# A change to a kernel

A Trainium2 kernel in Tile. Each change is traced through the code before it is run; then its result is given, and at the end why.

## The inputs

From the reference program:

~~~python
D_MODEL = 1024
BATCH = 1
SEQ = 2048
DEPTH = 1
N_HEADS = 16
HEAD_DIM = D_MODEL // N_HEADS
N_MIXERS = 2
CHUNK = 64
LEFT_CHUNKS = 8
BAND = (LEFT_CHUNKS + 1) * CHUNK
REL_CLIP = 128
N_REL = (CHUNK - 1) + REL_CLIP + 1
Q_BLOCK = 128
D_FF = int(math.ceil(D_MODEL * 8 / 3 / 256) * 256)
N_A_LAYERS = (DEPTH + N_MIXERS - 1) // N_MIXERS
RMS_EPS = 1e-6
kernel_name = "hybrid_chunkattn_stickbreak_trunk"
_drawn_inputs = setup_inputs
def setup_inputs(seed: int = 0) -> dict:
    key = jax.random.key(seed)
    ks = jax.random.split(key, 12)
    d, f = D_MODEL, D_FF
    nrm = lambda k, shape, fan: jax.random.normal(k, shape, jnp.float32) * (fan ** -0.5)
    gain = lambda k: 1.0 + 0.02 * jax.random.normal(k, (DEPTH, d), jnp.float32)
    return {
        "x": jax.random.normal(ks[0], (BATCH, SEQ, d), jnp.float32),
        "g_pre_mix": gain(ks[1]),
        "g_post_mix": gain(ks[2]),
        "w_qkv": nrm(ks[3], (DEPTH, d, 3 * d), d),
        "w_o": nrm(ks[4], (DEPTH, d, d), d),
        "rel_bias": 0.5 * jax.random.normal(ks[5], (N_A_LAYERS, N_HEADS, N_REL), jnp.float32),
        "g_pre_ffn": gain(ks[6]),
        "g_post_ffn": gain(ks[7]),
        "w_gate": nrm(ks[8], (DEPTH, d, f), d),
        "w_up": nrm(ks[9], (DEPTH, d, f), d),
        "w_down": nrm(ks[10], (DEPTH, f, d), f),
    }
def setup_inputs(seed=0):
    import zlib
    import numpy as np
    out = dict(_drawn_inputs(seed))
    spreads = {}
    factors = {'g_post_mix': 3.414, 'g_pre_ffn': 3.305, 'g_post_ffn': 4.957}
    for name, (base, spread) in spreads.items():
        noise = np.random.default_rng([zlib.crc32(name.encode()), seed]).standard_normal(out[name].shape)
        drawn = base * np.exp(spread * noise) if base else spread * noise
        out[name] = __import__('jax').numpy.asarray(drawn.astype(out[name].dtype))
    for name, factor in factors.items():
        out[name] = (out[name] * factor).astype(out[name].dtype)
    return out
~~~

## The kernel

This version passes the check below.

~~~python
from contextlib import ExitStack
import concourse.bass as bass
import concourse.tile as tile
from concourse import mybir
from concourse._compat import with_exitstack
from concourse.masks import make_identity
F32 = mybir.dt.float32
F32R = mybir.dt.float32r
AF = mybir.ActivationFunctionType
ALU = mybir.AluOpType
PSUM = bass.MemoryType.PSUM
DRAM = bass.MemoryType.DRAM
P = 128
D = 1024
SEQ = 2048
NH = 16
NPAIR = NH // 2
DFF = 2816
KT = D // P
HALF = 512
GROUP = 2 * HALF
NG = SEQ // GROUP
NF = DFF // P
LEFT = 4
N_REL = 192
EXT = 768
EPS = 1e-6
BIG = 1.0e38
C512 = 0.216
C256 = 0.110
QK_COST = 2 * KT * 3 * C512
V_COST = 4 * KT * 3 * C256
@with_exitstack
def trunk(
    ctx: ExitStack,
    tc: tile.TileContext,
    x: bass.AP,
    gains: bass.AP,
    w_a: bass.AP,
    w_o: bass.AP,
    rel_bias: bass.AP,
    w_gu: bass.AP,
    w_d: bass.AP,
    out: bass.AP,
):
    nc = tc.nc
    pe, act, dve, pool, sp = nc.tensor, nc.scalar, nc.vector, nc.gpsimd, nc.sync
    const = ctx.enter_context(tc.tile_pool(name="const", bufs=1))
    dram = ctx.enter_context(tc.tile_pool(name="dram", bufs=1, space=DRAM))
    wp = ctx.enter_context(tc.tile_pool(name="wp", bufs=2))
    hp = ctx.enter_context(tc.tile_pool(name="hp", bufs=2))
    xp = ctx.enter_context(tc.tile_pool(name="xp", bufs=2))
    ps = ctx.enter_context(tc.tile_pool(name="ps", bufs=2, space=PSUM))
    ident = const.tile([P, P], F32, name="ident")
    make_identity(nc, ident)
    neg_half = const.tile([P, 1], F32, name="neg_half")
    dve.memset(neg_half, -0.5)
    ones = const.tile([P, 1], F32, name="ones")
    dve.memset(ones, 1.0)
    gt = const.tile([P, 4, KT], F32, name="gt")
    sp.dma_start(gt, gains)
    PRE_MIX, POST_MIX, PRE_FFN, POST_FFN = range(4)
    x1_d = [dram.tile([P, KT, HALF], F32, name=f"x1_{i}") for i in range(2 * NG)]
    attn_d = [[dram.tile([P, HALF], F32, name=f"attn_{p}_{i}") for p in range(NPAIR)] for i in range(2 * NG)]
    khist_d = [[dram.tile([P, 2, HALF], F32, name=f"kh_{p}_{g}") for p in range(NPAIR)] for g in range(NG - 1)]
    vhist_d = [[dram.tile([P, 4, 256], F32, name=f"vh_{j}_{g}") for j in range(NPAIR // 2)] for g in range(NG - 1)]
    n_bounce = [0]
    ext_d = dram.tile([NH, EXT], F32, name="ext_d")
    with tc.tile_pool(name="extp", bufs=1) as extp:
        ext = extp.tile([NH, EXT], F32, name="ext")
        dve.memset(ext, 0.0)
        sp.dma_start(ext[:, 64 : 64 + N_REL], rel_bias)
        dve.tensor_copy(
            ext[:, 64 + N_REL :],
            ext[:, 63 + N_REL : 64 + N_REL].to_broadcast([NH, EXT - 64 - N_REL]),
        )
        sp.dma_start(ext_d, ext)
    plan = []
    for g in range(NG):
        plan += [w_a[n] for n in range(3 * NPAIR // 2)]
        plan += [w_o[c] for c in range(4)] * 2
    for g in range(NG):
        for c in range(NF // 2):
            plan += [w_gu[2 * c], w_gu[2 * c + 1], w_d[c]]
    ready = []
    def fetch():
        n = len(ready)
        if n == len(plan):
            return
        hi = wp.tile([P, 2048], F32R, tag="whi", name=f"whi_{n}")
        lo = wp.tile([P, 2048], F32R, tag="wlo", name=f"wlo_{n}")
        for c in range(2):
            s = slice(c * 1024, c * 1024 + 1024)
            raw = wp.tile([P, 1024], F32, tag="raw", name=f"raw_{n}_{c}", bufs=1)
            sp.dma_start(raw, plan[n][:, s])
            act.activation(hi[:, s], raw, AF.Copy)
            dve.tensor_tensor(lo[:, s], raw, hi[:, s].bitcast(F32), op=ALU.subtract)
        ready.append((hi, lo))
    taken = [0]
    def take(kk, ahead=True):
        n = taken[0]
        taken[0] += 1
        if len(ready) == n:
            fetch()
        if ahead:
            fetch()
        return tuple(w.rearrange("p (k c) -> p k c", k=kk) for w in ready[n])
    def products(pt, a_hi, a_lo, b_hi, b_lo, first, last):
        pe.matmul(pt, a_hi, b_hi, start=first, stop=False)
        pe.matmul(pt, a_hi, b_lo, start=False, stop=False)
        pe.matmul(pt, a_lo, b_hi, start=False, stop=last)
    def scratch(name):
        return xp.tile([P, 640], F32, tag="sc", name=name, bufs=4)
    def add_square(src, total, first, eng):
        if first:
            act.activation(total, src, AF.Square)
            return
        sq = scratch("sq")[:, :HALF]
        act.activation(sq, src, AF.Square)
        eng.tensor_tensor(total, total, sq, op=ALU.add)
    def rstd_rows(total, dst):
        pt = ps.tile([P, HALF], F32, tag="mm", name="pssq")
        for b in range(4):
            pe.matmul(pt[:, b : b + 1], total[:, b * P : b * P + P], ones, start=True, stop=True)
        m = const.tile([P, 4], F32, tag="ms", name="ms", bufs=2)
        dve.tensor_scalar(m, pt[:, 0:4], 1.0 / D, EPS, op0=ALU.mult, op1=ALU.add)
        r = const.tile([P, 4], F32, tag="rs", name="rs", bufs=2)
        pool.tensor_tensor(r, m, neg_half.to_broadcast([P, 4]), op=ALU.pow)
        d = dram.tile([4, P], F32, name=f"rstd_{n_bounce[0]}")
        n_bounce[0] += 1
        sp.dma_start(d.rearrange("b t -> t b"), r)
        e = d[0:1, 0:1]
        sp.dma_start(dst, bass.AP(tensor=e.tensor, offset=e.offset, ap=[[0, P], [1, HALF]]))
    class Prep:
        def __init__(self, src, gain):
            self.src, self.gain = src, gain
        def load(self, eng=None):
            t = xp.tile([P, 10 * HALF], F32, tag="big", name="prep", bufs=1)
            self.t = t.rearrange("p (k c) -> p k c", k=10)
            for k in range(KT):
                sp.dma_start(self.t[:, k, :], self.src[:, k, :])
                add_square(self.t[:, k, :], self.t[:, 8, :], k == 0, eng or pool)
        def rstd(self):
            rstd_rows(self.t[:, 8, :], self.t[:, 9, :])
        def write(self, name):
            ht = hp.tile([P, 2, KT, HALF], F32R, tag="ht", name=name)
            for k in range(KT):
                h = self.t[:, k, :]
                dve.scalar_tensor_tensor(
                    h, h, gt[:, self.gain, k : k + 1], self.t[:, 9, :], op0=ALU.mult, op1=ALU.mult
                )
                act.activation(ht[:, 0, k, :], h, AF.Copy)
                dve.tensor_tensor(ht[:, 1, k, :], h, ht[:, 0, k, :].bitcast(F32), op=ALU.subtract)
            return ht
    class Post:
        def __init__(self, y, nrm, gain, res, dst):
            self.y, self.gain, self.res, self.dst = y, gain, res, dst
            self.total = nrm
        def square(self, dt, src, eng=None):
            add_square(src, self.total, dt == 0, eng or pool)
        def rstd(self):
            rstd_rows(self.total, self.total)
        def write(self, eng=None):
            for dt in range(KT):
                y = self.y[dt]
                io = xp.tile([P, HALF], F32, tag="io", name="res", bufs=3)
                sp.dma_start(io, self.res[:, dt, :])
                dve.scalar_tensor_tensor(
                    y, y, gt[:, self.gain, dt : dt + 1], self.total, op0=ALU.mult, op1=ALU.mult
                )
                (eng or pool).tensor_tensor(io, io, y, op=ALU.add)
                sp.dma_start(self.dst[:, dt, :], io)
    heads = (slice(0, 64), slice(64, 128))
    phase = {}
    hts = {}
    ats = {}
    qs, ks, vs, bias = {}, {}, {}, {}
    def bias_tile(h):
        t = phase["ap"].tile([P, 640], F32, tag="bias", name=f"bias{h}", bufs=3)
        e = ext_d[h : h + 1, 0:1]
        sp.dma_start(t, bass.AP(tensor=e.tensor, offset=e.offset, ap=[[1, P], [1, 640]]))
        pool.memset(t[0:64, 0:64], -BIG)
        pool.memset(t[64:128, 576:640], -BIG)
        return t
    def v_job(g, s, j, whi, wlo):
        ap, ht = phase["ap"], hts[s]
        if s == 0 and g > 0:
            v = ap.tile([P, 4, 256], F32, tag="v", name=f"vh_{g}_{j}", bufs=5)
            sp.dma_start(v, vhist_d[g - 1][j])
            vs[g, -1, j] = v
        v = ap.tile([P, 4, 256], F32, tag="v", name=f"v_{g}_{s}_{j}", bufs=5)
        for t2 in range(2):
            pt = ps.tile([P, 2, 256], F32, tag="mm", name="pv_")
            for u in range(2):
                c = slice((2 * t2 + u) * P, (2 * t2 + u) * P + P)
                for k in range(KT):
                    products(
                        pt[:, u, :], ht[:, 0, k, c], ht[:, 1, k, c], whi[:, k, :], wlo[:, k, :],
                        k == 0, k == KT - 1,
                    )
                    yield 3 * C256
            act.activation(v[:, 2 * t2 : 2 * t2 + 2, :], pt, AF.Copy)
        vs[g, s, j] = v
        if s == 1 and g + 1 < NG:
            sp.dma_start(vhist_d[g][j], v)
    def qk_job(g, s, p, whi, wlo, middle=None, end=None):
        ap, ht = phase["ap"], hts[s]
        q = ap.tile([P, 3, HALF], F32R, tag="q", name=f"q_{g}_{s}_{p}", bufs=2)
        here = slice((s + 1) * HALF, (s + 2) * HALF)
        a, b = heads
        for which in range(2):
            pt = ps.tile([P, HALF], F32, tag="mm", name="pqk")
            c = slice(which * P, which * P + P)
            for k in range(KT):
                products(
                    pt, whi[:, k, c], wlo[:, k, c], ht[:, 0, k, :], ht[:, 1, k, :], k == 0, k == KT - 1
                )
                yield 3 * C512
                if which == 0 and k == KT // 2 and middle:
                    middle()
            if which == 0:
                act.activation(q[a, 0, :], pt[a, :], AF.Copy, scale=0.125)
                act.activation(q[b, 1, :], pt[b, :], AF.Copy, scale=0.125)
                for h, own in enumerate(heads):
                    dve.scalar_tensor_tensor(
                        q[own, 2, :], pt[own, :], 0.125, q[own, h, :].bitcast(F32),
                        op0=ALU.mult, op1=ALU.subtract,
                    )
                act.activation(q[b, 0, :], pt[a, :], AF.Copy, scale=0.125)
                act.activation(q[a, 1, :], pt[b, :], AF.Copy, scale=0.125)
            else:
                if end:
                    end()
                if s == 0:
                    kk = ap.tile([P, 2, 3 * HALF], F32R, tag="k", name=f"k_{g}_{p}", bufs=2)
                    ks[g, p] = kk
                    if g > 0:
                        sp.dma_start(kk[:, :, 0:HALF].bitcast(F32), khist_d[g - 1][p])
                kk = ks[g, p]
                for h, (own, other) in enumerate(((a, b), (b, a))):
                    act.activation(kk[own, h, here], pt[own, :], AF.Copy)
                    dve.tensor_tensor(
                        kk[other, h, here], pt[own, :], kk[own, h, here].bitcast(F32), op=ALU.subtract
                    )
        qs[g, s, p] = q
        if s == 1 and g + 1 < NG:
            sp.dma_start(khist_d[g][p], kk[:, :, here].bitcast(F32))
    class Attend:
        def __init__(self, g, s, p):
            self.g, self.s, self.p = g, s, p
            self.prev = (g, s) != (0, 0)
            self.sc = {}
            self.pT = None
        def blocks(self, ib):
            if not self.prev:
                return [(r, r) for r in range(ib + 1)]
            return [(r, 4 - ib + r if r <= ib else r - 1 - ib) for r in range(5)]
        def scores(self, ib):
            g, s, p = self.g, self.s, self.p
            ap = phase["ap"]
            if (g, p, "bias") not in bias:
                bias[g, p, "bias"] = [bias_tile(2 * p + h) for h in range(2)]
            q, kk = qs[g, s, p], ks[g, p]
            cols = slice(ib * P, ib * P + P)
            if self.prev:
                n, k0 = 640, s * HALF + ib * P
                cuts = [(P, 512, 768), (768, 1024, 1408)]
            else:
                n, k0 = (ib + 1) * P, HALF
                cuts = [(0, n), (512, 512 + n)]
            st = phase["psa"].tile([P, 3 * HALF], F32, tag="S", name="st", bufs=1)
            for h in range(2):
                own = heads[h]
                c0 = cuts[h][0]
                for a, b in zip(cuts[h][:-1], cuts[h][1:]):
                    key = slice(k0 + a - c0, k0 + b - c0)
                    pe.matmul(st[:, a:b], q[:, h, cols], kk[:, h, key], start=True, stop=False)
                    pe.matmul(st[:, a:b], q[own, 2, cols], kk[own, h, key], start=False, stop=True)
                sc = scratch("sc")
                nmax = ap.tile([P, 1], F32, tag="nmax", name="nmax", bufs=4)
                rows = ap.tile([P, 2], F32, tag="rows", name="rows", bufs=4)
                t = bias[g, p, "bias"][h]
                rev = t[:, n - 1 :: -1] if n == 640 else t[:, 0:n][:, ::-1]
                dve.tensor_tensor_reduce(
                    out=sc[:, :n], in0=st[:, c0 : c0 + n], in1=rev, scale=-1.0, scalar=3.0e38,
                    op0=ALU.add, op1=ALU.min, accum_out=nmax,
                )
                act.activation(
                    sc[:, :n], sc[:, :n], AF.Exp, bias=nmax, scale=-1.0, accum_out=rows[:, 0:1]
                )
                dve.reciprocal(rows[:, 1:2], rows[:, 0:1])
                pool.tensor_scalar(
                    sc[:, :n], sc[:, :n], rows[:, 1:2], 1.0, op0=ALU.mult, op1=ALU.mult
                )
                self.sc[ib, h] = sc
        def transposed(self, ib, fill):
            if self.pT is None:
                t = xp.tile([P, 10 * HALF], F32, tag="big", name="pT", bufs=1)
                self.pT = t.rearrange("p (h r q) -> p h r q", h=2, r=5)
            cols = slice(ib * P, ib * P + P)
            sc = [self.sc.pop((ib, h)) for h in range(2)]
            blocks = self.blocks(ib)
            for h in range(2):
                part = blocks[:4]
                tt = phase["psa"].tile([P, 4, P], F32, tag="tt", name="tt", bufs=2)
                for u, (r, b) in enumerate(part):
                    pe.transpose(tt[:, u, :], sc[h][:, b * P : b * P + P], ident)
                dst = self.pT[:, h, 0 : len(part), cols]
                if h == 0:
                    dve.tensor_copy(dst, tt[:, : len(part), :])
                else:
                    act.activation(dst, tt[:, : len(part), :], AF.Copy)
            fill()
            if self.prev:
                r, b = blocks[4]
                tt = phase["psa"].tile([P, 4, P], F32, tag="tt", name="tt", bufs=2)
                for h in range(2):
                    pe.transpose(tt[:, h, :], sc[h][:, b * P : b * P + P], ident)
                dve.tensor_copy(self.pT[:, :, 4, cols], tt[:, 0:2, :])
        def output(self):
            g, s, p = self.g, self.s, self.p
            j = p // 2
            cur = vs[g, s, j]
            before = (vs[g, 0, j] if s else vs.get((g, -1, j))) if self.prev else None
            terms = [(0, cur, 0, 0, HALF)]
            for r in range(1, 5 if self.prev else 4):
                if self.prev:
                    terms.append((r, before, r - 1, 0, r * P))
                if r < 4:
                    terms.append((r, cur, r, r * P, HALF))
            po = phase["psa"].tile([P, HALF], F32, tag="po", name="po", bufs=1)
            for n, (r, v, kb, c0, c1) in enumerate(terms):
                for h in range(2):
                    c = (p % 2) * P + h * 64
                    pe.matmul(
                        po[heads[h], c0:c1], v[:, kb, c : c + 64], self.pT[:, h, r, c0:c1],
                        start=n == 0, stop=n == len(terms) - 1,
                    )
            if p < NPAIR - 1:
                ot = xp.tile([P, HALF], F32, tag="io", name="ot", bufs=3)
                dve.tensor_copy(ot, po)
                sp.dma_start(attn_d[2 * g + s][p], ot)
            else:
                at = ats[g, s]
                act.activation(at[:, 0, p, :], po, AF.Copy)
                dve.tensor_tensor(at[:, 1, p, :], po, at[:, 0, p, :].bitcast(F32), op=ALU.subtract)
            said.add(("pv", g, s, p))
    def gather(g, s):
        at = hp.tile([P, 2, KT, HALF], F32R, tag="ht", name=f"at_{g}_{s}")
        for p in range(NPAIR - 1):
            a = xp.tile([P, HALF], F32, tag="io", name="al", bufs=3)
            sp.dma_start(a, attn_d[2 * g + s][p])
            act.activation(at[:, 0, p, :], a, AF.Copy)
            dve.tensor_tensor(at[:, 1, p, :], a, at[:, 0, p, :].bitcast(F32), op=ALU.subtract)
        ats[g, s] = at
    def o_half(g, s, at_step):
        while (g, s) not in ats:
            yield None
        at = ats[g, s]
        ap = phase["ap"]
        if s == 0:
            ys = [ap.tile([P, 2, HALF], F32, tag="v", name=f"y_{c}", bufs=5) for c in range(5)]
            y = [ys[n // 2][:, n % 2, :] for n in range(10)]
        else:
            ys = [
                ap.tile([P, 6 * HALF], F32, tag="k", name=f"y_{c}", bufs=2).rearrange("p (k c) -> p k c", k=6)
                for c in range(2)
            ]
            y = [ys[n // 6][:, n % 6, :] for n in range(10)]
        i = 2 * g + s
        post = Post(y[:KT], y[8], POST_MIX, x[i], x1_d[i])
        for dt in range(KT):
            if dt % 2 == 0:
                whi, wlo = take(KT)
            if dt in at_step:
                at_step[dt]()
            pt = ps.tile([P, HALF], F32, tag="mm", name="py")
            c = slice((dt % 2) * P, (dt % 2) * P + P)
            for k in range(KT):
                while k == KT - 1 and ("pv", g, s, NPAIR - 1) not in said:
                    yield None
                products(
                    pt, whi[:, k, c], wlo[:, k, c], at[:, 0, k, :], at[:, 1, k, :], k == 0, k == KT - 1
                )
                yield 3 * C512
            act.activation(y[dt], pt, AF.Copy)
            post.square(dt, pt)
        posts[g, s] = post
    def gate_up(f, s, whi, wlo, middle=None, end=None):
        pts = []
        for which in range(2):
            pt = ps.tile([P, HALF], F32, tag="mm", name="pgu")
            c = slice(which * P, which * P + P)
            for k in range(KT):
                products(
                    pt, whi[:, k, c], wlo[:, k, c], hts[s][:, 0, k, :], hts[s][:, 1, k, :],
                    k == 0, k == KT - 1,
                )
                yield 3 * C512
                if which == 0 and k == KT // 2 and middle:
                    middle()
            pts.append(pt)
        if end:
            end()
        fp = phase["fp"]
        if f % 2 == 0 and s == 0:
            phase["a_hi"] = fp.tile([P, 2, GROUP], F32R, tag="ahi", name=f"ahi_{f}", bufs=2)
            phase["a_lo"] = fp.tile([P, 2, GROUP], F32R, tag="alo", name=f"alo_{f}", bufs=2)
        a_hi, a_lo = phase["a_hi"], phase["a_lo"]
        a = scratch("a")[:, :HALF]
        act.activation(a, pts[0], AF.Silu)
        dve.tensor_tensor(a, a, pts[1], op=ALU.mult)
        cols = slice(s * HALF, s * HALF + HALF)
        act.activation(a_hi[:, f % 2, cols], a, AF.Copy)
        dve.tensor_tensor(a_lo[:, f % 2, cols], a, a_hi[:, f % 2, cols].bitcast(F32), op=ALU.subtract)
    def down(c, whi, wlo, accs, posts=None, at_step=None):
        a_hi, a_lo = phase["a_hi"], phase["a_lo"]
        for n in range(2 * KT):
            s, dt = (n // KT, n % KT) if posts else (n % 2, n // 2)
            if at_step and n in at_step:
                at_step[n]()
            cols = slice(s * HALF, s * HALF + HALF)
            d = slice(dt * P, dt * P + P)
            pt = phase["psf"].tile([P, HALF], F32, tag="pd", name="pd", bufs=6)
            for k in range(2):
                products(
                    pt, whi[:, k, d], wlo[:, k, d], a_hi[:, k, cols], a_lo[:, k, cols], k == 0, k == 1
                )
            yield 6 * C512
            acc = accs[dt][:, cols]
            if c == 0:
                dve.tensor_copy(acc, pt)
            else:
                dve.tensor_tensor(acc, pt, acc, op=ALU.add)
            if posts:
                posts[s].square(dt, acc, dve)
    def run(*steps):
        def go():
            for f in steps:
                f()
        return go
    def dense():
        preps = [Prep(x[s], PRE_MIX) for s in range(2)]
        preps[0].load(dve)
        fetch()
        preps[0].rstd()
        hts[0] = preps[0].write("h_0_0")
        preps[1].load(dve)
        def write(n, name):
            def go():
                hts[n] = preps[n].write(name)
            return go
        for g in range(NG):
            for p in range(NPAIR):
                qw = take(KT, ahead=p > 0)
                if p == 0:
                    vw = take(KT, ahead=False)
                    steps = (preps[1].rstd,), (write(1, f"h_{g}_1"),)
                    if g > 0:
                        last = posts[g - 1, 1]
                        steps = (last.rstd, preps[1].rstd), (last.write, write(1, f"h_{g}_1"))
                    yield from qk_job(g, 0, 0, *qw, middle=run(*steps[0]), end=run(*steps[1]))
                    said.add(("qk", g, 0, 0))
                    yield from v_job(g, 0, 0, *vw)
                    yield from qk_job(g, 1, 0, *qw)
                    said.add(("qk", g, 1, 0))
                    fetch()
                    yield from v_job(g, 1, 0, *vw)
                    continue
                for s in range(2):
                    yield from qk_job(g, s, p, *qw)
                    said.add(("qk", g, s, p))
                if p % 2 == 0:
                    vw = take(KT)
                    for s in range(2):
                        yield from v_job(g, s, p // 2, *vw)
            yield from o_half(g, 0, {})
            n = 2 * (g + 1)
            preps = (
                [Prep(x[n + s], PRE_MIX) for s in range(2)]
                if g + 1 < NG
                else [Prep(x1_d[s], PRE_FFN) for s in range(2)]
            )
            yield from o_half(
                g, 1,
                {
                    1: posts[g, 0].rstd, 2: posts[g, 0].write, 3: preps[0].load, 5: preps[0].rstd,
                    6: write(0, f"h_{g + 1}_0"), 7: preps[1].load,
                },
            )
        for g in range(NG):
            accs = None
            for c in range(NF // 2):
                last = c == NF // 2 - 1
                for f in (2 * c, 2 * c + 1):
                    w = take(KT)
                    hooks = [{}, {}]
                    if f == 0 and g == 0:
                        post = posts[NG - 1, 1]
                        hooks[0] = dict(
                            middle=run(post.rstd, preps[1].rstd),
                            end=run(post.write, write(1, "h2_0_1"), close_attention),
                        )
                    elif f == 0:
                        post = posts["f", g - 1, 1]
                        hooks[0] = dict(middle=post.rstd, end=run(post.write))
                    elif g + 1 < NG and f == NF - 2:
                        preps = [Prep(x1_d[2 * (g + 1) + s], PRE_FFN) for s in range(2)]
                        hooks[0] = dict(middle=preps[0].load)
                        hooks[1] = dict(end=preps[0].rstd)
                    elif g + 1 < NG and f == NF - 1:
                        hooks[0] = dict(end=write(0, f"h2_{g + 1}_0"))
                        hooks[1] = dict(end=preps[1].load)
                    for s in range(2):
                        yield from gate_up(f, s, *w, **hooks[s])
                if accs is None:
                    accs = [
                        phase["fp"].tile([P, GROUP], F32, tag=f"acc{dt}", name=f"acc_{g}_{dt}", bufs=1)
                        for dt in range(KT)
                    ]
                w = take(2)
                if not last:
                    yield from down(c, *w, accs)
                    continue
                mine = []
                for s in range(2):
                    nrm = phase["fp"].tile([P, HALF], F32, tag="nrm", name=f"nrm_{g}_{s}", bufs=2)
                    cols = slice(s * HALF, s * HALF + HALF)
                    mine.append(
                        Post(
                            [a[:, cols] for a in accs], nrm,
                            POST_FFN, x1_d[2 * g + s], out[2 * g + s],
                        )
                    )
                    posts["f", g, s] = mine[-1]
                steps = {10: mine[0].rstd, 12: mine[0].write}
                if g + 1 < NG:
                    steps[6] = preps[1].rstd
                    steps[8] = write(1, f"h2_{g + 1}_1")
                yield from down(c, *w, accs, mine, steps)
        end = posts["f", NG - 1, 1]
        end.rstd()
        end.write(dve)
    def open_ffn():
        phase["fp"] = stack_f.enter_context(tc.tile_pool(name="fp", bufs=2))
        phase["psf"] = stack_f.enter_context(tc.tile_pool(name="psf", bufs=2, space=PSUM))
    def close_attention():
        stack_a.close()
        open_ffn()
    said = set()
    posts = {}
    stack_a, stack_f = ExitStack(), ExitStack()
    ctx.enter_context(tc.manual_schedule(engines={mybir.EngineType.PE}))
    phase["ap"] = stack_a.enter_context(tc.tile_pool(name="ap", bufs=2))
    phase["psa"] = stack_a.enter_context(tc.tile_pool(name="psa", bufs=2, space=PSUM))
    work = dense()
    spent = [0.0]
    owed = [0.0]
    def fill(t):
        owed[0] += t
        while owed[0] > 0:
            c = next(work)
            if c is None:
                owed[0] = 0.0
                return
            spent[0] += c
            owed[0] -= c
    def until(key):
        while key not in said:
            c = next(work)
            assert c is not None, key
            spent[0] += c
            owed[0] -= c
    for g in range(NG):
        until(("qk", g, 0, 0))
        spent[0] = owed[0] = 0.0
        jobs = [Attend(g, i % 2, i // 2) for i in range(2 * NPAIR)]
        due, total = [], 0.0
        for p in range(NPAIR):
            seq = []
            if p == 0:
                seq = [("v", 0), ("qk", 1), ("v", 1)]
            else:
                seq = [("qk", 0), ("qk", 1)] + ([("v", 0), ("v", 1)] if p % 2 == 0 else [])
            for kind, s in seq:
                total += QK_COST if kind == "qk" else V_COST
                i = 2 * p + s
                due.append((4 * i - 1.4 if kind == "qk" else 4 * i + 4, total))
        slots = 8 * NPAIR
        for t in range(-1, slots):
            left = [(c - spent[0]) / max(d - t, 0.5) for d, c in due if c > spent[0]]
            rate = max(left + [3.8])
            if t + 1 < slots:
                job = jobs[(t + 1) // 4]
                until(("qk", g, job.s, job.p))
                job.scores((t + 1) % 4)
            fill(0.25 * rate)
            if t > 0 and t % 4 == 0:
                jobs[t // 4 - 1].output()
                i = t // 4 - 1
                fill(0.2 * rate)
            else:
                fill(0.2 * rate)
            if t >= 0:
                jobs[t // 4].transposed(t % 4, lambda: fill(0.15 * rate))
            fill(0.4 * rate)
            for s in range(2):
                if (g, s) not in ats and ("qk", g, s, NPAIR - 1) in said and ("pv", g, s, NPAIR - 2) in said:
                    gather(g, s)
        fill(2.0)
        jobs[-1].output()
    for c in work:
        pass
    stack_f.close()
_INS = ["x", "gains", "w_a", "w_o", "rel_bias", "w_gu", "w_d"]
def _layout(inputs):
    import numpy as np
    a = {k: np.asarray(v) for k, v in inputs.items()}
    def rows(w):
        return np.transpose(w.reshape(-1, P, w.shape[1]), (1, 0, 2))
    wqkv, wo, wg, wu, wd = (rows(a[n][0]) for n in ("w_qkv", "w_o", "w_gate", "w_up", "w_down"))
    slabs = []
    for p in range(NPAIR):
        slabs.append(
            np.concatenate([wqkv[:, :, P * p : P * p + P], wqkv[:, :, D + P * p : D + P * p + P]], axis=2)
        )
        if p % 2 == 0:
            c = 2 * D + P * p
            slabs.append(wqkv[:, :, c : c + 256])
    gu = [
        np.concatenate([wg[:, :, P * f : P * f + P], wu[:, :, P * f : P * f + P]], axis=2) for f in range(NF)
    ]
    gains = np.stack([a[n][0] for n in ("g_pre_mix", "g_post_mix", "g_pre_ffn", "g_post_ffn")])
    return {
        "x": np.transpose(a["x"].reshape(SEQ // HALF, HALF, KT, P), (0, 3, 2, 1)),
        "gains": np.transpose(gains.reshape(4, KT, P), (2, 0, 1)),
        "w_a": np.stack([s.reshape(P, 2048) for s in slabs]),
        "w_o": np.stack([wo[:, :, 256 * c : 256 * c + 256].reshape(P, 2048) for c in range(4)]),
        "rel_bias": a["rel_bias"].reshape(NH, N_REL),
        "w_gu": np.stack([s.reshape(P, 2048) for s in gu]),
        "w_d": np.stack([wd[:, 2 * c : 2 * c + 2, :].reshape(P, 2048) for c in range(NF // 2)]),
    }
def kernel(**inputs):
    import numpy as np
    import concourse.bacc as bacc
    from concourse.bass_utils import run_bass_kernel_spmd
    nc = bacc.Bacc("TRN2", target_bir_lowering=False, num_devices=1)
    arrays, args = {}, []
    laid = _layout(inputs)
    for name in _INS:
        v = np.ascontiguousarray(laid[name])
        arrays[f"in_{name}"] = v
        args.append(nc.dram_tensor(f"in_{name}", v.shape, mybir.dt.from_np(v.dtype), kind="ExternalInput").ap())
    out = nc.dram_tensor("out_dram", (SEQ // HALF, P, KT, HALF), F32, kind="ExternalOutput").ap()
    with tile.TileContext(nc) as tc:
        trunk(tc, *args, out)
    r = run_bass_kernel_spmd(nc, [arrays], core_ids=[0])
    y = r.results[0]["out_dram"]
    return np.ascontiguousarray(np.transpose(y, (0, 3, 2, 1))).reshape(1, SEQ, D)
~~~

## The check

Each version is built for the chip and then run in the instruction-level simulator with its race detector on. The run must end, and the outputs must be finite and agree with the reference within bounds. A version can fail by a data race, a semaphore race, a deadlock, NaN or inf, wrong values, a read of memory that it has not written, or a refusal by the build. The simulator fills memory that was never written with NaN and refuses most reads of bytes that still belong to an earlier tile. Tile gives a tile its slot at its first write; tiles of one tag take their slots in the order in which the code first writes them, while other ready work may be reordered; a deadlock over slots is found when the kernel is built.

## Change 1, to the kernel above

~~~diff
--- before.py
+++ after.py
@@ -276,6 +276,8 @@
                     key = slice(k0 + a - c0, k0 + b - c0)
                     pe.matmul(st[:, a:b], q[:, h, cols], kk[:, h, key], start=True, stop=False)
                     pe.matmul(st[:, a:b], q[own, 2, cols], kk[own, h, key], start=False, stop=True)
+            for h in range(2):
+                c0 = cuts[h][0]
                 sc = scratch("sc")
                 nmax = ap.tile([P, 1], F32, tag="nmax", name="nmax", bufs=4)
                 rows = ap.tile([P, 2], F32, tag="rows", name="rows", bufs=4)
~~~

### Trace

1. The single hunk, in `Attend.scores`, splits the `for h in range(2):` loop in two. The first loop keeps `own`, `c0` and the score matmuls into `st`. The second recomputes `c0 = cuts[h][0]` and holds the softmax chain. It touches `st` (tag "S", `bufs=1`, `[P, 1536]` fp32, three PSUM banks), tags "sc" (4 slots), "nmax" (4), "rows" (4), the bias tiles and `self.sc`. No instruction, shape or engine is added.

2. Does the second loop use a name left stale by the first? It reads `c0`, `n`, `st`, `h` and `t`. `c0` is set anew per `h`, `t = bias[g, p, "bias"][h]` is set inside the loop, and `n` and `st` are set before both loops. `own`, `a`, `b` and `key` keep their h = 1 values but appear only in the matmul lines. `self.sc[ib, h] = sc` still runs once per head.

3. Does head 1's write land on columns head 0 has yet to read? This is the new exposure, since head 1's matmuls are now traced before head 0's `tensor_tensor_reduce`.
With `self.prev`, `cuts = [(P, 512, 768), (768, 1024, 1408)]` and n = 640. Head 0 writes 128:512 and 512:768 and reads `st[:, 128:768]`. Head 1 writes 768:1024 and 1024:1408 and reads `st[:, 768:1408]`.
Without `prev` (g = 0, s = 0), ib = 0 gives 0:128 and 512:640, and ib = 3 gives 0:512 and 512:1024.
The ranges are disjoint in every case, and each read covers exactly the columns written for that head.

4. Do accumulation groups clash in a shared bank? A bank holds 512 fp32 columns: bank 0 is 0:512, bank 1 is 512:1024, bank 2 is 1024:1536. With `prev`, head 0's piece 512:768 and head 1's piece 768:1024 share bank 1. The Trainium skill, "PSUM — Partial Sum Buffer", states that a first matmul clears the written-bits, not the data, over the whole bank on the quadrants it writes.
PE order in bank 1 is: 512:768 `start=True`, 512:768 `start=False, stop=True`, 768:1024 `start=True`, 768:1024 `start=False, stop=True`. Head 0's group is complete before head 1's start clears the bits. No later matmul in this call adds to 512:768, so its sums survive for the VectorE read.

5. Is that PE order sure? `tc.manual_schedule(engines={mybir.EngineType.PE})` names the PE, and the PE sequence is identical before and after: four pairs with `prev`, two without, and no `fill` between them. The same skill page states that matmuls start and complete in program order, so the PSUM writes land as listed in step 4.

6. Can PE writes and the VectorE read meet in bank 1? Before the change, head 0's read of 128:768 was traced ahead of head 1's write to 768:1024. That order is now reversed. Tile serializes any same-bank pair of two engines within one tensor, and `st` is one tile. Head 0's reduce therefore waits for the last matmul into bank 1. The matmuls into 1024:1408 are in bank 2, which `st[:, 128:768]` does not touch. Head 1's reduce waits on banks 1 and 2 as their reader.

7. Do different row tiles write one bank unguarded? The second matmul of each pair uses `q[own, 2, cols]` and `kk[own, h, key]`: rows 0:64 for h = 0 and rows 64:128 for h = 1. The skill page "PSUM — Partial Sum Buffer" warns that different row tiles of one tiling mode must not write one bank at once. The old VectorE read between the heads no longer separates them.
In bank 1 the sequence is full rows, rows 0:64, full rows (`q[:, 1, cols]`, `kk[:, 1, key]`), rows 64:128. The full-row matmul sits between the two half-row ones and uses the array rows of both. It starts and ends in order between them. Head 1's own next pair, full rows then 64:128, goes to bank 2. Without `prev` the heads use banks 0 and 1 separately. How the race detector models this pair is not in the printed lines.

8. Can slots deadlock? "sc" and "nmax" are first written by the reduce, h = 0 then h = 1, as before, and "rows" by the `Exp` activation in the same order. At t = -1 block 0 takes two "sc" slots. At t = 0 block 1 takes two more, and `transposed(0)` then frees the first pair. That count of 4 is unchanged. "S" has one slot, and the next call's first matmul waits for both reduces. Those reduces now depend only on matmuls already earlier in PE order, so no new cycle forms. Space is unchanged.

9. The forecast is a pass. Values, slots and PE order are the same, and only the dependency in bank 1 changes direction. The riskiest access is head 1's `st[:, 768:1024]` write ahead of head 0's read. It is closed by the disjoint `cuts` line, by `stop=True` ending head 0's group first, and by bank-level ordering on `st`. The residual risk is a bank conflict reported between the half-row matmuls of step 7.

Verdict before the run: it passes the check (chance of passing: 88 in 100).

### Result

The version failed with a data race.

~~~text
PsumBankConflict: PSUM bank conflict (core 0): PE WRITE(st_675) and the earlier PE WRITE(st_675) both use PSUM bank 3, partitions 0-31, and nothing orders them: the earlier instruction is PE instruction #256 and engine PE is only synchronized with PE instructions through #228. PSUM collision: two Tensor Engine matmuls from different row tiles (stationary operands at SBUF partitions 0 and 64, tiling mode 64x128) write the same PSUM bank quadrant (partitions 0-127 and 0-127) without ordering. The PE array runs different row tiles of one tiling mode concurrently; on trn2 this is NRT error 1004 (PSUM_COLLISION) at 4 or more fp32 columns per matmul and silently wrong sums at 1-2 columns.
Prior Instruction I-679 :  PE Matmult out=[dt.float32@st_675_set+512:[[1536, 128], [1, 256]]] in=[dt.float32r@k_0_0_362_set+896:[[3072, 64], [1, 256]], dt.float32r@q_0_1_0_521_set+1024:[[1536, 64], [1, 128]]] start_tensor_calc=False stop_tensor_calc=True tile_size=(64, 128) tile_position=(0, 0) 
Current Instruction I-681 :  PE Matmult out=[dt.float32@st_675_set+768:[[1536, 128], [1, 256]]] in=[dt.float32r@k_0_0_362_set+198656:[[3072, 64], [1, 256]], dt.float32r@q_0_1_0_521_set+99328:[[1536, 64], [1, 128]]] start_tensor_calc=False stop_tensor_calc=True tile_size=(64, 128) tile_position=(64, 0) 
~~~

## Trying a fix

The message names two PE writes to one `st` with nothing ordering them: I-679, columns 512:768, stationary rows at partition 0, and I-681, columns 768:1024, rows at partition 64. They are the half-row matmuls `q[own, 2, cols]` of head 0 and head 1; with `prev`, `cuts` puts both pieces in the tile's second bank. The added second `for h` line moved head 0's `tensor_tensor_reduce`, whose read had separated them, behind both. Step 7 saw the pair but took the full-row matmul between them as the order; the check does not accept it. A repair must order the row tiles or remove them. Two banks per head do not fit: "mm", "S", "tt" and "po" fill all eight. A low plane per head, in both halves of `q`, makes every score matmul full-row and keeps the split loops.

~~~diff
--- before.py
+++ after.py
@@ -206,5 +206,5 @@
     def qk_job(g, s, p, whi, wlo, middle=None, end=None):
         ap, ht = phase["ap"], hts[s]
-        q = ap.tile([P, 3, HALF], F32R, tag="q", name=f"q_{g}_{s}_{p}", bufs=2)
+        q = ap.tile([P, 4, HALF], F32R, tag="q", name=f"q_{g}_{s}_{p}", bufs=2)
         here = slice((s + 1) * HALF, (s + 2) * HALF)
         a, b = heads
@@ -222,9 +222,10 @@
                 act.activation(q[a, 0, :], pt[a, :], AF.Copy, scale=0.125)
                 act.activation(q[b, 1, :], pt[b, :], AF.Copy, scale=0.125)
-                for h, own in enumerate(heads):
-                    dve.scalar_tensor_tensor(
-                        q[own, 2, :], pt[own, :], 0.125, q[own, h, :].bitcast(F32),
-                        op0=ALU.mult, op1=ALU.subtract,
-                    )
+                for h, (own, other) in enumerate(((a, b), (b, a))):
+                    for rows in (own, other):
+                        dve.scalar_tensor_tensor(
+                            q[rows, 2 + h, :], pt[own, :], 0.125, q[own, h, :].bitcast(F32),
+                            op0=ALU.mult, op1=ALU.subtract,
+                        )
                 act.activation(q[b, 0, :], pt[a, :], AF.Copy, scale=0.125)
                 act.activation(q[a, 1, :], pt[b, :], AF.Copy, scale=0.125)
@@ -271,10 +272,9 @@
             st = phase["psa"].tile([P, 3 * HALF], F32, tag="S", name="st", bufs=1)
             for h in range(2):
-                own = heads[h]
                 c0 = cuts[h][0]
                 for a, b in zip(cuts[h][:-1], cuts[h][1:]):
                     key = slice(k0 + a - c0, k0 + b - c0)
                     pe.matmul(st[:, a:b], q[:, h, cols], kk[:, h, key], start=True, stop=False)
-                    pe.matmul(st[:, a:b], q[own, 2, cols], kk[own, h, key], start=False, stop=True)
+                    pe.matmul(st[:, a:b], q[:, 2 + h, cols], kk[:, h, key], start=False, stop=True)
             for h in range(2):
                 c0 = cuts[h][0]
~~~

No score matmul uses half the rows any more, so bank sharing is left to PE queue order. The other half adds only the small low-by-low product, which belongs to the exact score. `q` grows by 2 KiB per slot, 4 KiB in all: the attention pool reaches about 67.75 KiB per partition, under the 68 KiB that the later `fp` pool takes in the same place. The remaining risks are the extra half-shifting write, of a kind `kk` already uses, and bank ordering on `st`. Chance of passing: 90 in 100.

The patched version passed the check.

The run confirms that full-row score matmuls clear the conflict with both heads' matmuls still traced ahead of the softmax; the patched version was not run on a chip. The patch cures the fault: no two row tiles are left to write one bank of `st`. It gives up 4 KiB per partition and adds two VectorE writes per `qk_job`. Elsewhere, the matmuls of `output` already use full rows, so nothing needs mending there.

## Why change 1 failed

The message and the Trainium skill, "PSUM — Partial Sum Buffer", give the same rule: different row tiles of one tiling mode must not write one bank at once, and software must order them.

In the passing kernel, head 0's `tensor_tensor_reduce` waited for head 0's matmuls, and head 1's write into the shared bank waited for that reduce. Without that chain only queue order remained.

The message reports error 1004 on trn2 for such a collision at 4 or more fp32 columns, so a chip is exposed if the two writes overlap. Whether the full-row matmul between them prevents overlap there was not run.

The trace in hindsight. Step 7 found the pair, cited the rule and noted that the VectorE read no longer separates the heads. It then closed the suspicion on the full-row matmul: "It starts and ends in order between them." That took in-order start and end to mean no overlap. The Trainium skill, "TensorE: Matmul & The Clock Gate", shows row-tiled matmuls starting about 4 ns apart and running concurrently while staying in program order. In-order completion therefore does not show that two half-row matmuls are kept apart.

The printed code showed `own = heads[h]` giving rows 0:64, then 64:128, with no other engine's access left between the two writes. That was enough to forecast the failure.

Steps 3 and 4 hold, with banks numbered within `st`. Step 9 listed the conflict only as "residual risk" and ranked head 1's write against head 0's read as the riskiest access. "Bank-level ordering on `st`" does close that pair, but it orders two engines, not two PE writes. Its claim that "only the dependency in bank 1 changes direction" missed that the reversal also removed the wait between the two half-row matmuls. The patched version needs no such wait, because its score matmuls all use the full rows.

To carry over. When a change moves a VectorE or ScalarE read out from between matmuls into one PSUM tile, list the PE writes that share a bank and compare the start partition and the row count of their operands. Two different row tiles of one tiling mode writing the same quadrant of one bank need a real wait or an explicit drain between them, separate banks or the same row tile; program order on the PE does not count between them. A full-row matmul next to a half-row one is not such a pair: the passing kernel has both in one bank.
